# A change to a kernel

A Trainium2 kernel in raw Bass. Each change is traced through the code before it is run; then its result is given, and at the end why.

## The inputs

From the reference program:

~~~python
D_MODEL = 1024
BATCH = 1
SEQ = 1024
DEPTH = 1
N_Q_HEADS = 8
N_KV_HEADS = 2
HEAD_DIM = 64
WINDOW = 128
ATTN_BLOCK = WINDOW
ROPE_THETA = 10000.0
MLSTM_HEADS = 4
MLSTM_HEAD_DIM = 128
MLSTM_CHUNK = 64
CONV_WIDTH = 4
D_FF = -(-8 * D_MODEL // (3 * 256)) * 256
NORM_EPS = 1e-6
ATTN_Q_WIDTH = N_Q_HEADS * HEAD_DIM
ATTN_KV_WIDTH = N_KV_HEADS * HEAD_DIM
MLSTM_WIDTH = MLSTM_HEADS * MLSTM_HEAD_DIM
IN_SPLIT_SIZES = (ATTN_Q_WIDTH, ATTN_KV_WIDTH, ATTN_KV_WIDTH,
                  MLSTM_WIDTH, MLSTM_WIDTH, MLSTM_WIDTH, MLSTM_WIDTH,
                  MLSTM_HEADS, MLSTM_HEADS, D_MODEL, D_MODEL)
IN_WIDTH = sum(IN_SPLIT_SIZES)
RET_HEADS = 8
DSA_HEADS = 8
RET_WIDTH = RET_HEADS * HEAD_DIM
DSA_WIDTH = DSA_HEADS * HEAD_DIM
MIX_WIDTH = RET_WIDTH + DSA_WIDTH
IDX_HEADS = 8
IDX_DIM = 64
TOPK_MAX = 256
RET_CHUNK = 128
Q_BLOCK = 128
D_FF_2 = 2816
CONV_WIDTH_2 = 3
EPS = 1e-6
_drawn_inputs = setup_inputs
def setup_inputs(seed=0):
    out = dict(first_inputs(seed))
    for name, value in second_inputs(seed + 1).items():
        if name != "x":
            out[name + "_2"] = value
    return out
def setup_inputs(seed=0):
    import zlib
    import numpy as np
    out = dict(_drawn_inputs(seed))
    spreads = {}
    factors = {'conv_b': 8.0,
     'attn_sinks': 7.722,
     'mix_norm_post_2': 4.027,
     'ffn_norm_pre_2': 3.753,
     'ffn_norm_post_2': 5.511,
     'conv_b_2': 7.57}
    for name, (base, spread) in spreads.items():
        noise = np.random.default_rng([zlib.crc32(name.encode()), seed]).standard_normal(out[name].shape)
        drawn = base * np.exp(spread * noise) if base else spread * noise
        out[name] = __import__('jax').numpy.asarray(drawn.astype(out[name].dtype))
    for name, factor in factors.items():
        out[name] = (out[name] * factor).astype(out[name].dtype)
    return out
~~~

## The kernel

This version passes the check below. Parts that the changes do not touch are left out, as marked.

~~~python
import itertools
import numpy as np
from contextlib import ExitStack
import concourse.bass as bass
from concourse import mybir
F32 = mybir.dt.float32
R32 = mybir.dt.float32r
I32 = mybir.dt.int32
ALU = mybir.AluOpType
ACT = mybir.ActivationFunctionType
AX = mybir.AxisListType
P = 128
SEQ = 1024
D = 1024
TB = SEQ // P
KD = D // P
HALF = SEQ // 2
# ... lines 18 to 27 left out
OFF_RET, OFF_AQ, OFF_AKV, OFF_IQ, OFF_IK = 0, 2048, 2560, 2688, 3200
# ... lines 29 to 33 left out
        self.eng, self.sem, self.base, self.k, self.i, self.per = eng, sem, 0, 0, None, 0
    def start(self, i, per):
        self.base, self.k, self.i, self.per = self.base + self.k, 0, i, per
    def end(self, trips):
        assert self.k == self.per, (self.k, self.per)
        self.base, self.k, self.i = self.base + trips * self.per, 0, None
# ... lines 40 to 45 left out
        at = self.base + self.k
# ... lines 47 to 49 left out
        self.nc, self.dram, self.n, self.sems, self.cursor = nc, dram, 0, [], 0
        self.base = -(-nc.sbuf_base // 64) * 64
    def sem(self, name):
        self.n += 1
        self.sems.append(self.nc.alloc_semaphore(name=f"{name}_{self.n}"))
        return self.sems[-1]
# ... lines 56 to 59 left out
    def lay(self, kb, name, shape, dt=F32):
        self.n += 1
        return self.nc.alloc_sbuf_tensor_at(f"sb_{name}_{self.n}", shape, dt, offset=self.base + int(kb * 1024))
    def sb(self, scope, name, shape, dt=F32):
        at = self.cursor
# ... lines 65 to 70 left out
    core.cursor = min(core.cursor, at)
class Pair:
    def __init__(self, hi, lo):
        self.hi, self.lo = hi, lo
    def __getitem__(self, i):
        return Pair(self.hi[i], self.lo[i])
# ... lines 77 to 82 left out
    def tile(self, k, t):
        return self.parts[t // 4][:, k, t % 4 * P:(t % 4 + 1) * P]
def multiply(nc, out, stationary, moving, start, stop):
    nc.tensor.matmul(out, stationary.hi, moving.hi, start=start, stop=False)
    nc.tensor.matmul(out, stationary.hi, moving.lo, start=False, stop=False)
    return nc.tensor.matmul(out, stationary.lo, moving.hi, start=False, stop=stop)
# ... lines 89 to 92 left out
def in_chunks(eng, round_, chain=None, per=0):
# ... lines 94 to 108 left out
        wv = dr["w_ada"].rearrange("a (k p) n -> p (a k) n", p=P)
# ... lines 110 to 157 left out
        self.core, self.wt, self.acc, self.modc, self.cst, self.col = core, wt, acc, modc, cst, col
# ... lines 159 to 161 left out
        self.wv = core.dram["w_ada"].rearrange("a (k p) n -> p (a k) n", p=P)
# ... lines 163 to 195 left out
def norm_phase(core, x_sb, h, gain, shift, cst, ms, load=None):
# ... lines 197 to 201 left out
        y_ready, hi_done, root = core.sem("y_ready"), core.sem("hi_done"), core.sem("root")
        turned, val_ready, split_done = core.sem("turned"), core.sem("val_ready"), core.sem("split_done")
# ... lines 204 to 267 left out
        self.nc, self.cst, self.pos, self.cos, self.sin, self.zeros = core.nc, cst, pos, cos, sin, zeros
# ... lines 269 to 302 left out
def rows_phase(core, h, wv, chunks, cos, sin, cst, late=None):
# ... lines 304 to 311 left out
        raw_got = [core.sem(f"raw_got{k}") for k in range(KD)]
        hi_done, split_done, k_used = core.sem("hi_done"), core.sem("split_done"), core.sem("k_used")
        gemm_done, dve_read, act_read = core.sem("gemm_done"), core.sem("dve_read"), core.sem("act_read")
        rr_ready, turned, turn_out, own = core.sem("rr_ready"), core.sem("turned"), core.sem("turn_out"), core.sem("own")
        items = [(c, t) for c in range(len(chunks)) for t in range(TB)]
# ... lines 317 to 471 left out
        self.core, self.nc, self.cst, self.if_rows, self.b_i, self.b_f = core, core.nc, cst, if_rows, b_i, b_f
# ... lines 473 to 477 left out
        (self.turned, self.abs_ready, self.exp_out, self.ln_done, self.rows_ready, self.exp_done, self.g_turned) = (core.sem(n) for n in (
            "gates_turned", "abs_ready", "gate_exp", "ln_done", "gate_rows_ready", "gate_exps", "g_turned"))
# ... lines 480 to 528 left out
        for q, at in enumerate(LANES):
# ... lines 530 to 545 left out
def window_phase(core, at, h, wv, qT, kT, v, sink, yaT, taps, conv_bias, qkT, soT, gates_of, cst):
    nc, lay = core.nc, core.lay
# ... lines 548 to 560 left out
     pv_done, o_read, ot_done, ya_out, own, passed) = (core.sem(n) for n in (
        "tile_done", "base_done", "taps_done", "silu_done", "o_done", "hi_done", "split_done", "s_done", "s_read", "neg_ready", "sunk", "exp_done",
        "t_done", "t_out_act", "t_out_dve", "pv_done", "o_read", "ot_done", "ya_out", "own", "passed"))
    ps = lambda j: core.ps[:, 2 * j:2 * j + 2, :].rearrange("p b n -> p (b n)")
    column = lambda m: OFF_MQK + m * P if m < n_qk else OFF_MO + (m - n_qk) * P if m < M else OFF_GA
    with nc.Block() as block:
# ... lines 567 to 580 left out
        def _(pe):
            def steps(s, first, last):
                m, hf = s // 2, s % 2
                if first == 0:
                    if hf == 0:
                        pe.wait_ge(split_done, m + 1)
                    if m >= 2:
                        if m - 2 < n_qk:
                            pe.wait_ge(taps_done, m - 1)
                        else:
                            pe.wait_ge(o_done, m - 1 - n_qk)
                for k in range(first, last):
                    done = multiply(nc, core.ps[:, 2 * (m % 2) + hf, :], w[:, m % 2, k], h.half(k, hf), k == 0, k == KD - 1)
                if last == KD:
                    done.then_inc(mm_done, 1)
            def scores(u):
# ... lines 597 to 599 left out
                for q in range(4):
                    pair, base = (4 * g + q) // 2, HD * (q % 2)
# ... lines 602 to 703 left out
        def _(act):
# ... lines 705 to 723 left out
            def base(m):
# ... lines 725 to 754 left out
def split_tile(nc, pool, passed, hi_done, count, raw, w, done):
    pool.sem_inc(passed, 1)
    nc.gpsimd.tensor_scalar(w.hi, raw, 1.0, 0.0, ALU.mult, ALU.add).then_inc(hi_done, 1)
    pool.wait_ge(hi_done, count)
    nc.gpsimd.tensor_tensor(w.lo, raw, w.hi.bitcast(F32), ALU.subtract).then_inc(done, 1)
def recurrent_phase(core, at, h, wv, wba, wbm, qT, kT, v, R, gcol, dec, yaT, soT, w_norm, ya, ym, mT, spill, next_w, cst):
    nc, lay = core.nc, core.lay
# ... lines 762 to 777 left out
     ya_lo, ym_hi, ym_lo, own, passed) = (core.sem(n) for n in (
        "gate_done", "sig_done", "hi_done", "split_done", "wb_split", "br_done", "merged", "r_done", "s_done", "k_turned", "inter_done",
        "intra_done", "state_done", "w0_ready", "w_ready", "sw_ready", "kw_ready", "inter_out", "state_ready", "num_read", "h_ready",
        "centred", "squared", "sums", "rooted", "rows_ready", "h_turned", "y_out", "ya_hi", "ya_lo", "ym_hi", "ym_lo", "own", "passed"))
# ... lines 782 to 787 left out
    with nc.Block() as block:
# ... lines 789 to 826 left out
        def _(pool):
# ... lines 828 to 844 left out
            for st in range(STEPS):
# ... lines 846 to 848 left out
                T = at_step(st, 3, 2 * KD, KD + 1)
# ... lines 850 to 858 left out
        def _(pe):
            def gate(s, first, last):
# ... lines 861 to 866 left out
                for k in range(first, last):
                    done = multiply(nc, core.ps[:, hf, :], w[:, T % 2, k], h.half(k, hf), k == 0, k == KD - 1)
# ... lines 869 to 1049 left out
        def _(act):
# ... lines 1051 to 1057 left out
            def weights(n):
                act.wait_ge(w0_ready, n + 1)
                if n:
                    act.wait_ge(sw_ready, n)
                for hd in range(MH):
                    nc.scalar.activation(w1[:, hd], w0[:, hd], ACT.Exp, bias=gcol[:, n, 0, hd:hd + 1]).then_inc(w_ready, 1)
# ... lines 1064 to 1104 left out
class Up:
    def __init__(self, core, at, h, wg, wu, actT, next_w, conv=None):
        self.core, self.nc, self.h, self.sources, self.actT, self.conv = core, core.nc, h, (wg, wu), actT, conv
# ... lines 1108 to 1111 left out
        self.next_w, self.next_lo = next_w, core.lay(raw_at + 4, "next_lo", [P, D], R32)
# ... lines 1113 to 1120 left out
    def first_w(self, n):
# ... lines 1122 to 1137 left out
    def next_first(self):
# ... lines 1139 to 1154 left out
        nc, core, h = self.nc, self.core, self.h
        def first(n, hf, turned=()):
# ... lines 1157 to 1183 left out
    def act(self, act):
        nc, y = self.nc, self.y
        with act.Fori(0, self.rounds) as i:
            for j in range(2):
                act.wait_ge(self.act_done, i * 2 + (j + 1))
                if self.conv:
                    taps, bias = self.conv
                    at = lambda row, s: bass.ds(i * 2 + (row * 2 * FT + s * FT + j), 1)
                    for s in range(2):
                        act.wait_ge(self.mm_done, i * 4 + (2 * j + s + 3))
                        nc.scalar.activation(y[:, j, s], self.banks(j, s), ACT.Identity, scale=taps[:, at(2, s)],
                                             bias=bias[:, at(0, s)]).then_inc(self.base_done, 1)
# ... lines 1196 to 1203 left out
        chain = Chain(dve, self.own)
# ... lines 1205 to 1230 left out
class Closing:
    BANKS = [0, 1, 2, 3, 4, 5, 6, 7, 0, 1, 2, 3, 6, 7, 1, 3]
    def __init__(self, core, at, tile, kt, wv, gain, mix, x_dram, out_dram, cst, h=None, h_gain=None, h_shift=None, late_banks=(5, 7, 1, 3), first=None):
        self.core, self.nc, self.tile, self.kt, self.wv, self.gain, self.mix = core, core.nc, tile, kt, wv, gain, mix
        self.x_dram, self.out_dram, self.cst, self.h, self.h_gain, self.h_shift = x_dram, out_dram, cst, h, h_gain, h_shift
        lay = core.lay
# ... lines 1237 to 1239 left out
        self.late_banks, self.first = late_banks, first
# ... lines 1241 to 1284 left out
    def highs(self, u):
        return 2 * u - (1 if u and self.first else 0)
# ... lines 1287 to 1318 left out
    def sp(self, sp, ahead=None):
# ... lines 1320 to 1345 left out
        first, many = (0, 8) if u < self.kt else (8 + (u - self.kt) // self.kt * 4, 4)
        self.products(pe, u, range(first, first + many)).then_inc(self.k_done, 1)
    def products(self, pe, u, places):
# ... lines 1349 to 1353 left out
        for i in places:
# ... lines 1355 to 1362 left out
            done = multiply(nc, self.core.ps[:, self.BANKS[i], :], self.a[:, self.a_slot(u), t % 4 * P:(t % 4 + 1) * P], w, k == 0, k == kt - 1)
# ... lines 1364 to 1473 left out
    def shape(self, act, n):
# ... lines 1475 to 1478 left out
        self.nc.scalar.activation(self.value(n), self.core.ps[:, self.turn_bank(n), :], ACT.Identity, scale=self.h_gain[:, k:k + 1],
                                  bias=self.h_shift[:, k:k + 1] if self.h_shift is not None else 0.0).then_inc(self.val_ready, 1)
# ... lines 1481 to 1517 left out
        nc, at = self.nc, slice(4 * half, 4 * half + 4)
# ... lines 1519 to 1526 left out
        chain = Chain(pool, self.summed)
# ... lines 1528 to 1548 left out
def close_and_up(core, closing, up):
    with core.nc.Block() as block:
# ... lines 1551 to 1573 left out
        def _(pool):
# ... lines 1575 to 1577 left out
            pool.sem_inc(up.split_done, 2)
# ... lines 1579 to 1581 left out
def close_last(core, closing):
    with core.nc.Block() as block:
# ... lines 1584 to 1597 left out
        def _(act):
            closing.act(act)
# ... lines 1600 to 1606 stand in the diff
    early = COS = 2 * TB * HD
    raw = [lay(base + 4 + 2 * n, f"iq_raw{n}", [P, W]) for n in range(3)]
    wi = Pair(lay(base + 10.5, "iq_w_hi", [P, KD, W], R32), lay(base + 26.5, "iq_w_lo", [P, KD, W], R32))
    ws_raw = lay(base + 70.75, "small_raw", [P, KD, WS])
    ws = Pair(lay(base + 42.5, "small_hi", [P, KD, WS], R32), lay(base + 49, "small_lo", [P, KD, WS], R32))
    rr, turned_by = lay(base + 77, "rotated", [P, 2, W]), lay(base + 83, "rope_sin", [P, W])
    rs = lay(base + 81, "rotated_keys", [P, 2, 4 * HD])
    m1, m2 = lay(base + 85, "key_cos", [P, 2, HD]), lay(base + 85.5, "key_sin", [P, 2, HD])
    q_rows = lay(base + 70.75, "iq_rows", [P, RH, 2, HD], R32)
# ... lines 1616 to 1618 left out
    items = [(I_, 2), (I_, 3)] + [(S_, t) for t in range(TB)] + [(I_, t) for t in range(4, TB)]
    number = {what: n for n, what in enumerate(items)}
    bank = lambda n: (0, 2, 1)[n % 3]
# ... lines 1622 to 1624 left out
    place = {what: n for n, what in enumerate(turns)}
    turn_bank = lambda m: (3, 4, 5)[m % 3] if m < 12 else 3
# ... lines 1627 to 1632 stand in the diff
        "s_done", "relu_done", "added", "own"))
    rotated = {what: n for n, what in enumerate(items)}
    with nc.Block() as block:
        @block.sync
        def _(sp):
            def ahead(u):
                v = u - kt
                if v == 16:
                    sp.wait_ge(closing.a_lo, kt)
                    sp.dma_start(tables[:, 0:COS], tables_dram[:, 0:COS]).then_inc(tables_got, 16)
                if v in range(18, 34, 2):
# ... lines 1644 to 1646 left out
                    sp.dma_start(raw[k % 3][:, :], wv[:, k, OFF_IQ:OFF_IK]).then_inc(raw_got[k % 3], 16)
            closing.sp(sp, ahead)
            sp.wait_ge(closing.k_done, 3 * kt)
            sp.dma_start(ws_raw[:, :, 0:2 * HD], wv[:, :, OFF_AKV:OFF_IQ]).then_inc(small_got, 16)
            sp.dma_start(ws_raw[:, :, 2 * HD:WS], wv[:, :, OFF_IK:W2]).then_inc(small_got, 16)
# ... lines 1652 to 1657 stand in the diff
            def before(n):
                c, t = items[n]
                if n == 2:
                    pe.wait_ge(closing.squared, closing.square_no(14))
                if n >= 3:
                    pe.wait_ge(dve_read, n - 2)
                    if items[n - 3][0] == S_:
                        pe.wait_ge(act_read, 2 * (items[n - 3][1] + 1))
            def steps(n, first, last):
                c, t = items[n]
                for k in range(first, last):
                    if n == 0:
                        pe.wait_ge(wi_lo, k + 1)
                    if (c, t) == (S_, 0):
                        pe.wait_ge(ws_lo, k + 1)
                    w, wide = ((wi, W), (ws, WS))[c]
                    done = multiply(nc, core.ps[:, bank(n), 0:wide], h.tile(k, t), w[:, k], k == 0, k == KD - 1)
                if last == KD:
                    done.then_inc(gemm_done, 1)
# ... lines 1677 to 1681 left out
            def turn(c, t, a=0):
# ... lines 1683 to 1688 left out
                if c == S_:
                    pe.wait_ge(rr_ready, number[c, t] + 1)
# ... lines 1691 to 1772 left out
        def _(dve):
# ... lines 1774 to 1779 left out
            def rope(n):
                c, t = items[n]
                dve.wait_ge(gemm_done, n + 1)
# ... lines 1783 to 1862 left out
        def _(act):
            def ahead(u):
                if u - kt in range(20, 36, 2):
                    k = (u - kt - 20) // 2
                    act.wait_ge(raw_got[k % 3], 16 * (k // 3 + 1))
                    nc.scalar.activation(wi.hi[:, k, :], raw[k % 3][:, :], ACT.Copy).then_inc(wi_hi, 1)
            def parts_high(t):
                act.wait_ge(rr_ready, number[I_, t] + 1)
# ... lines 1871 to 1874 left out
                nc.scalar.activation(q_rows[:, :, 0, :], rr[:, t % 2, :].rearrange("p (h e) -> p h e", e=HD), ACT.Copy).then_inc(q_hi, 1)
# ... lines 1876 to 1886 left out
            def copies(t):
                n = number[S_, t]
                act.wait_ge(dve_read, n + 1)
                nc.scalar.activation(av[:, t, :], core.ps[:, bank(n), HD:2 * HD], ACT.Copy).then_inc(act_read, 1)
                nc.scalar.activation(iw[:, t, :], core.ps[:, bank(n), 3 * HD:WS], ACT.Copy, scale=TINY).then_inc(act_read, 1)
# ... lines 1892 to 1941 left out
        def _(pool):
            def parts_low(t):
                pool.wait_ge(q_hi, t - 1)
                nc.gpsimd.tensor_tensor(q_rows[:, :, 1, :], rr[:, t % 2, :].rearrange("p (h e) -> p h e", e=HD),
                                        q_rows[:, :, 0, :].bitcast(F32), ALU.subtract).then_inc(q_lo, 1)
# ... lines 1947 to 1951 left out
            parts_low(2)
            for n in range(KD, 2 * KD):
# ... lines 1954 to 1959 stand in the diff
NP_ = len(PICKED)
SUMMED = tuple(range(NP_ - 4, NP_))
# ... lines 1962 to 1964 left out
class TopK:
    def __init__(self, core, scope, bias, tops):
        self.core, self.nc, self.bias, self.tops = core, core.nc, bias, tops
        self.cand, self.later, self.fell = (core.sb(scope, n, [P, NP_], I32) for n in ("cand", "later", "fell"))
        self.sign, self.cnt, self.need = (core.sb(scope, n, [P, NP_]) for n in ("sign", "cnt", "need"))
        at = core.cursor
# ... lines 1971 to 1993 left out
    def cut_rows(self, act):
        for j in range(NP_):
            act.wait_ge(self.signed, j + 1)
            high = self.rows(j).bitcast(mybir.dt.bfloat16).rearrange("p (n two) -> p n two", two=2)[:, :, 1:2]
            self.nc.scalar.activation(mask_of(self.tops, j).unsqueeze(2), high, ACT.Copy).then_inc(self.cut, 1)
    def compared(self, j, n):
        return mask_of(self.tops, j) if n < TOP_STEPS else self.rows(j)
    def compare(self, dve, chain, n):
        nc, at = self.nc, self.value(self.cand)
        if n == 0:
            dve.wait_ge(self.cut, NP_)
# ... lines 2005 to 2019 left out
    def decide(self, dve, chain, n):
        nc = self.nc
        dve.wait_ge(chain.sem, chain.base + chain.k)
# ... lines 2023 to 2045 left out
    def mark(self, pool, j):
        nc, e = self.nc, self.span(self.eq, j)
        pool.wait_ge(self.chosen, j + 1)
        nc.gpsimd.tensor_tensor(e, e, self.span(self.gt, j), ALU.add).then_inc(self.marked, 1)
        pool.wait_ge(self.marked, 2 * j + 1)
        nc.gpsimd.tensor_scalar(self.rows(j), e, -1.0, -NEG, ALU.add, ALU.mult).then_inc(self.marked, 1)
class Retention:
    def __init__(self, core, scope, mixT, qT, v_d, k_d, kr, vr, gr, sw, cst):
        self.core, self.nc, self.cst, self.mixT, self.qT = core, core.nc, cst, mixT, qT
# ... lines 2055 to 2088 left out
        nc, ps, vr = self.nc, self.core.ps, self.heads(self.vr[:, r % 2, :])
# ... lines 2090 to 2147 left out
    def gated(self, dve, chain, r, act_read, silu_at):
# ... lines 2149 to 2159 left out
        dve.sem_inc(self.st_ready, 1)
# ... lines 2161 to 2165 left out
Q_, K_, V_, G_, A_ = range(5)
STEPS = [max(n - 1, 0) for n in range(4 * TB)] + [BITS] * 11
class Sparse:
    def __init__(self, core, at, small_at, q_tiles, k_parts, av, bias, attT, cst, marked):
        lay = core.lay
        self.core, self.nc, self.q_tiles, self.k_parts, self.av, self.bias, self.attT, self.cst = core, core.nc, q_tiles, k_parts, av, bias, attT, cst
# ... lines 2172 to 2191 left out
        for at in range(0, SPAN[t], HALF):
# ... lines 2193 to 2226 left out
    def turn_rows(self, pe, t):
        pe.wait_ge(self.o_ready, t + 1)
        if t:
            pe.wait_ge(self.at_out, t)
        for j in range(4):
            last = self.nc.tensor.transpose(self.core.ps[:, self.out_bank(t), j * P:(j + 1) * P], self.ob[:, t % 4, 2 * j:2 * j + 2, :], self.cst["ident"])
        last.then_inc(self.ot_done, 1)
    def maximum(self, dve, chain, u):
# ... lines 2235 to 2238 left out
        bank = self.score_bank(u)
# ... lines 2240 to 2242 left out
        dve.sem_inc(self.s_free, 1)
# ... lines 2244 to 2283 left out
        self.nc.scalar.activation(self.attT[:, :, t * P:(t + 1) * P], self.core.ps[:, self.out_bank(t), :].rearrange("p (j q) -> p j q", q=P),
                                  ACT.Copy).then_inc(self.at_out, 1)
# ... lines 2286 to 2292 stand in the diff
    N = len(items)
    W = 512
    with ExitStack() as scope:
        top = TopK(core, scope, bias, tops)
        w = Pair(core.sb(scope, "w_hi", [P, KD, W], R32), core.sb(scope, "w_lo", [P, KD, W], R32))
        raw, rr = core.sb(scope, "w_raw", [P, 4, W]), core.sb(scope, "rotated", [P, 2, W])
        turned_by = core.sb(scope, "rope_sin", [P, W])
        ret = retention_of(core, scope)
        att = sparse_of(top.marked)
        bank = lambda n: n % 3 if n < A_ * TB else n % 2
        next_got, next_hi, next_done, passed = (core.sem(n) for n in ("next_got", "next_hi", "next_done", "passed"))
        raw_got = [core.sem(f"raw_got{k}") for k in range(4)]
        spilled = [core.sem(f"spilled{j}") for j in range(2)]
        (hi_done, lo_done, k_used, gemm_done, dve_read, act_read, rr_ready, turned, turn_out, own,
         q_hi, q_lo, q_turned, q_out) = (core.sem(n) for n in ("hi_done", "lo_done", "k_used", "gemm_done", "dve_read", "act_read", "rr_ready", "turned",
# ... lines 2308 to 2314 left out
        roped, rows_no = [0], [0]
# ... lines 2316 to 2318 left out
        def product(eng, n):
# ... lines 2320 to 2322 left out
            else:
                eng.wait_ge(gemm_done, c * (TB - 1) + t + 1)
        def row_slot_free(eng, n):
# ... lines 2326 to 2333 left out
            elif c == K_ and t < 2:
                eng.wait_ge(turned, place[Q_, TB - 2 + t] + 1)
            else:
                eng.wait_ge(spilled[m % 2], 16 * ((m - 2 - TB) // 2 + 1))
        with nc.Block() as block:
            @block.sync
            def _(sp):
                def weights(c, first, last):
                    for k in range(first, last):
                        n = c * KD + k
# ... lines 2344 to 2350 stand in the diff
                        if c == K_:
                            sp.wait_ge(rr_ready, roped[n])
                        else:
                            sp.wait_ge(act_read, t + 1)
                        sp.dma_start(spill[c - K_][0, t * P:(t + 1) * P, :], rr[:, rows_no[n - 1] % 2, :]).then_inc(spilled[rows_no[n - 1] % 2], 16)
                    if n == N:
                        break
                    c, t = items[n]
                    if (c, t) == (V_, 5) or c == G_ and 0 < t < TB - 1:
                        if c == V_:
                            sp.wait_ge(top.masked, TOP_STEPS * len(SUMMED) + 1)
# ... lines 2362 to 2367 left out
                sp.wait_ge(k_used, (A_ + 1) * KD)
                sp.dma_start(next_raw, next_w).then_inc(next_got, 16)
            @block.tensor
            def _(pe):
                def steps(n, first, last):
                    c, t = items[n]
# ... lines 2374 to 2380 stand in the diff
                            done.then_inc(gemm_done, 1)
                def turn_rows(n):
                    c, t = items[n]
                    pe.wait_ge(rr_ready, roped[n + 1])
                    for j in range(4):
                        last = nc.tensor.transpose(core.ps[:, 3, j * P:(j + 1) * P], rr[:, rows_no[n] % 2, j * P:(j + 1) * P], cst["ident"])
                    return last
# ... lines 2388 to 2397 left out
                def attending(n, t):
                    first, second = EARLY[t] if t in EARLY else ((), ())
# ... lines 2400 to 2415 left out
                def unit(u):
                    if (u + 2) % RH == 0 and u + 2 < TB * RH:
                        pe.wait_ge(q_out, (u + 2) // RH + 1)
                    if u + 2 == 4 * RH:
                        pe.wait_ge(dve_read, roped[N])
# ... lines 2421 to 2427 left out
                def bank_free(n):
                    last = n - 3 if items[n][0] != A_ else n - 2
                    if n >= 3:
                        if items[last][0] in (V_, G_):
                            pe.wait_ge(act_read, last - 2 * TB + 1)
                        else:
                            pe.wait_ge(dve_read, roped[last + 1])
                def pair(n, first, last):
                    for k in range(first, last):
                        steps(n, k, k + 1)
                        steps(n + 1, k, k + 1)
                for n, (c, t) in enumerate(items):
# ... lines 2440 to 2468 left out
                    elif c == A_:
                        if t < 3:
                            turn_free((G_, TB - 3 + t))
                            ret.turn_outputs(pe, TB - 3 + t).then_inc(turned, 1)
                        if t == 0:
                            ret.outputs(pe, TB - 1)
                        if t == 0:
# ... lines 2476 to 2486 stand in the diff
                    unit(u)
                    if u in (16, 20):
                        turn_parts(TB - 2 + (u == 20))
                    if u == 23:
                        pe.wait_ge(dve_read, roped[N])
# ... lines 2492 to 2496 left out
            def _(dve):
                chain = Chain(dve, own)
                ret.begin(dve, chain)
                top.begin(dve, chain)
                def rope(n):
                    c, t = items[n]
# ... lines 2503 to 2508 stand in the diff
                    hi = sin[:, t:t + 1, HD // 2:HD].to_broadcast([P, RH, HD // 2])
                    chain.note(nc.vector.tensor_tensor(a, src, co, ALU.mult))
# ... lines 2511 to 2518 stand in the diff
                    elif n and items[n - 1][0] == G_:
                        ret.gated(dve, chain, items[n - 1][1], act_read, TB + items[n - 1][1] + 1)
                for n in range(N + 1):
                    for at, s in enumerate(range(STEPS[n], STEPS[n + 1])):
                        top.compare(dve, chain, s)
# ... lines 2524 to 2531 left out
                    if n < N and items[n][0] == G_:
                        ret.decay(dve, items[n][1])
# ... lines 2534 to 2541 stand in the diff
                        top.add_up(dve, chain, j)
                    for u in first[1:]:
                        att.rows_of(dve, chain, u)
                    if j in range(NP_):
                        top.choose(dve, chain, j)
                    for u in second[0:1]:
                        att.rows_of(dve, chain, u)
                    if j == -1:
                        dve.wait_ge(turned, place[G_, TB - 3] + 1)
                    if j + 1 in range(NP_):
                        top.above_at(dve, chain, j + 1)
                    for u in second[1:]:
                        att.rows_of(dve, chain, u)
                for u in range(LATE, TB * RH):
                    att.rows_of(dve, chain, u)
# ... lines 2557 to 2569 stand in the diff
                        ret.age(pool, r - 1)
                        ret.roots(pool, r - 1)
# ... lines 2572 to 2586 stand in the diff
                pool.wait_ge(next_done, 1)
            @block.scalar
            def _(act):
# ... lines 2590 to 2596 stand in the diff
                def turn_done(what):
                    act.wait_ge(turned, place[what] + 1)
# ... lines 2599 to 2603 left out
                def parts_high(t):
                    act.wait_ge(rr_ready, roped[A_ * TB + t + 1])
                    if t:
                        act.wait_ge(q_turned, t)
                    nc.scalar.activation(q_rows[:, :, 0, :], rr[:, rows_no[A_ * TB + t] % 2, :].rearrange("p (h e) -> p h e", e=HD),
                                         ACT.Copy).then_inc(q_hi, 1)
                def parts_out(t):
# ... lines 2611 to 2617 stand in the diff
                    if c == G_:
                        turn_done((K_, t))
                        ret.keys_out().then_inc(turn_out, 1)
                        if t >= 3:
                            turn_done((G_, t - 3))
# ... lines 2623 to 2636 left out
                    if c == V_:
                        product(act, n)
                        row_slot_free(act, n)
                        nc.scalar.activation(rr[:, rows_no[n] % 2, :], core.ps[:, n % 3, :], ACT.Copy).then_inc(act_read, 1)
                    if c == G_:
                        product(act, n)
                        if t >= 3:
                            act.wait_ge(turned, place[G_, t - 3] + 1)
# ... lines 2645 to 2647 left out
                    first, second = EARLY[n - A_ * TB] if n - A_ * TB in EARLY else ((), ())
# ... lines 2649 to 2653 left out
                    for u in second[0:1]:
                        att.probs_of(act, u)
                    if 0 <= n - 2 - A_ * TB < TB - 2:
# ... lines 2657 to 2663 stand in the diff
                        att.probs_of(act, u)
                for u in range(LATE, TB * RH):
# ... lines 2666 to 2679 left out
    out, at = {}, 0
# ... lines 2681 to 2684 left out
def block_kernel(nc, dram, out, const_names, ret_names):
    tile_of = lambda w: w.rearrange("a (k p) n -> p (a k) n", p=P)
# ... lines 2687 to 2689 left out
    H, FREE, X = 7.5, 7.5 + 64, 7.5 + 160
    with ExitStack() as ctx:
        core = Core(nc, dram)
        core.ps = ctx.enter_context(nc.psum_tensor("psum", [P, 8, 512], F32))
        lay = core.lay
# ... lines 2695 to 2705 left out
        cst = {**views(consts, const_names), "ones": ones[:, :]}
# ... lines 2707 to 2712 left out
        w_in, w_in_2 = tile_of(dram["w_in"]), tile_of(dram["w_in_2"])
        cos, sin = lay(FREE + 32.5, "cos", [P, TB, HD]), lay(FREE + 34.5, "sin", [P, TB, HD])
# ... lines 2715 to 2736 left out
        window_phase(core, dict(raw=FREE + 98, w=w_tiles, y=FREE + 106, sc=FREE + 114, pr=FREE + 122, pT=FREE + 130, mask=FREE + 32.5), h, w_in,
                     qT, kT, v, sink, yaT, col("conv_w"), col("conv_b"), qkT, soT,
                     lambda: Gates(core, [FREE + a for a in (122, 126, 130, 32.5, 62, 61.25)], if_rows, bif[:, 0:1], bif[:, 1:2], cst,
                                   lane, R, gcol, dec, v_rows[:, :, :, MD:MD + 1]), cst)
# ... lines 2741 to 2743 left out
        recurrent_phase(core, dict(raw=FREE + 98, w=w_tiles, wb_raw=FREE + 32.5, wb=FREE + 52.5, sg=(FREE + 62, FREE + 134.25), work=FREE + 122, sq=FREE + 52.5),
# ... lines 2745 to 2747 left out
                        nc.dram_tensor("gates_kept", [2 * KD, P, HALF], F32, kind="Internal").ap(), tile_of(dram["w_out"])[:, 0, :], cst)
# ... lines 2749 to 2758 left out
        tables = lay(FREE, "tables", [P, wide_of(ret_names)])
        tab = views(tables, ret_names)
        cos, sin = (tab[n].rearrange("p (t e) -> p t e", t=TB) for n in ("cos2", "sin2"))
        cst2 = {**cst, **tab}
        closing = Closing(core, dict(raw=H + 32, w=H + 40, gain=H + 56, small=H + 60, a=(FREE + 88, FREE + 128), val=FREE + 11, x=(H, None)),
                          lambda k, hf: actT[:, hf, k, :], FT, tile_of(dram["w_ffn_down"]), post[:, 1], rows, stream[0], stream[1], cst,
                          h, col("mix_norm_pre_2"), None, late_banks=(6, 7), first=up.next_first())
        bias = lay(FREE + 42.5, "bias", [P, sum(SPAN)])
# ... lines 2767 to 2773 stand in the diff
        kr, vr = (lay(FREE + 26.5 + 4 * n, name, [P, 2, RH * HD]) for n, name in enumerate(("k_rows", "v_rows2")))
        gr = [lay(FREE + kb, f"gate_rows{n}", [P, RH * HD]) for n, kb in enumerate((34.5, 36.5, 79.375))]
        sw = lay(FREE + 38.5, "scores", [P, 2, 4, P])
        spill = [nc.dram_tensor(f"spill{n}", [1, SEQ, RH * HD], F32, kind="Internal").ap() for n in range(2)]
        q_rows = lay(FREE + 4, "q_rows", [P, RH, 2, HD], R32)
        q_tiles = [lay(FREE + at, f"q_tile{n}", [P, RH, P], R32) for n, at in enumerate((26.5, 30.5, 34.5, 38.5, 113.375, 117.375, 127.375, 131.375))]
        work_at(FREE + 70.75)
        attT = lay(FREE + 96, "attended", [P, 4, SEQ])
        next_raw = lay(H + 32, "next_raw", [P, 2, HALF])
        next_first = Pair(lay(FREE + 81.5, "next_hi", [P, 2, HALF], R32), lay(FREE + 85.5, "next_lo", [P, 2, HALF], R32))
# ... lines 2784 to 2790 stand in the diff
                          tile_of(dram["w_out_2"]), col("mix_norm_post_2"), lay(FREE + 26.5, "rows_mid2", [P, TB, D]),
                          stream[1], stream[2], cst, h, col("ffn_norm_pre_2"), None, first=next_first[:, :])
        w_up = tile_of(dram["w_up_2"])
        up = Up(core, (FREE + 96, FREE + 112, FREE + 120, FREE + 74.5), h, w_up[:, :, 0:FF], w_up[:, :, FF:2 * FF], actT,
                tile_of(dram["w_down_2"])[:, 0, :], (col("conv_w_2"), col("conv_b_2")))
# ... lines 2796 to 2802 left out
def shape_constants():
# ... lines 2804 to 2816 left out
    cos, sin = np.cos(ang), np.sin(ang)
# ... lines 2818 to 2829 left out
def kernel(**inputs):
# ... lines 2831 to 2845 left out
    dram = {n: nc.dram_tensor(f"in_{n}", a.shape, _mybir.dt.from_np(a.dtype), kind="ExternalInput").ap() for n, a in arrays.items()}
# ... lines 2847 to 2850 left out
~~~

## The check

Each version is built for the chip and then run in the instruction-level simulator with its race detector on. The run must end, and the outputs must be finite and agree with the reference within bounds. A version can fail by a data race, a semaphore race, a deadlock, NaN or inf, wrong values, a read of memory that it has not written, or a refusal by the build. The simulator fills memory that was never written with NaN and refuses most reads of bytes that still belong to an earlier tile. The race detector takes semaphore waits and drains, with what follows from them, as order. Queue order serves between TensorE's matmuls and transposes, except in the row-tile case below; on another engine it does not order a compute instruction's write after an earlier compute instruction's read, whatever the distance. It also counts as data races, when nothing orders them, two engines on one PSUM bank and 32-partition quadrant, reads included; two matmuls from different row tiles of one tiling mode into one bank and quadrant; and two Pool instructions in which different Q7 cores both read or both write the same 16 partitions, the cores being counted from each operand's start partition. A wait on an engine's compute instruction covers its earlier compute instructions. Most reads of SBUF or PSUM bytes last written under another tensor's name are refused, padding included.

## Change 1, to the kernel above

~~~diff
--- before.py
+++ after.py
@@ -1600,7 +1600,7 @@
         @block.gpsimd
         def _(pool):
             closing.pool(pool)
-def scores_phase(core, closing, h, wv, base, tables, tables_dram, cos, sin, cst, k_hi, k_lo, av, iw, bias):
+def scores_phase(core, closing, h, wv, base, tables, tables_dram, cos, sin, cst, k_hi, k_lo, av, iw, bias, first_raw, first_w):
     nc, lay = core.nc, core.lay
     W, WS = 512, 2 * HD + HD + RH
     kt = closing.kt
@@ -1627,6 +1627,7 @@
     parts_no = {what: n for n, what in enumerate(w for w in turns if w[0] == I_)}
     raw_got = [core.sem(f"iq_raw_got{n}") for n in range(3)]
     small_got, tables_got, rest_got = core.sem("small_got"), core.sem("tables_got"), core.sem("rest_got")
+    first_got, first_hi, first_done, passed = (core.sem(n) for n in ("first_got", "first_hi", "first_done", "passed"))
     (wi_hi, wi_lo, ws_hi, ws_lo, gemm_done, dve_read, act_read, rr_ready, q_hi, q_lo, turned, turn_hi, keys_out, parts_out_done, s_done, relu_done, added,
      own) = (core.sem(n) for n in (
         "wi_hi", "wi_lo", "ws_hi", "ws_lo", "item_done", "dve_read", "act_read", "rr_ready", "iq_hi", "iq_lo", "parts_turned", "turn_hi", "keys_out", "parts_out",
@@ -1652,6 +1653,8 @@
             closing.store(sp, 1)
             sp.wait_ge(wi_lo, KD)
             sp.dma_start(tables[:, COS:], tables_dram[:, COS:]).then_inc(rest_got, 16)
+            sp.wait_ge(gemm_done, len(items))
+            sp.dma_start(first_raw[:, :, :], wv[:, 0:2, OFF_RET:OFF_RET + W]).then_inc(first_got, 16)
             sp.wait_ge(rest_got, 16)
         @block.tensor
         def _(pe):
@@ -1954,6 +1957,9 @@
                 closing.high(pool, n)
             for t in range(3, TB):
                 parts_low(t)
+            pool.wait_ge(first_got, 16)
+            split_tile(nc, pool, passed, first_hi, 1, first_raw[:, :, :], first_w[:, :, :], first_done)
+            pool.wait_ge(first_done, 1)
 SPAN = [(t + 1) * P for t in range(TB)]
 AT = [sum(SPAN[:t]) for t in range(TB)]
 PICKED = range(TOPK // P, TB)
@@ -2286,7 +2292,7 @@
 EARLY = {4: ((), (0, 1)), 5: ((2, 3), (4, 5)), 6: ((6, 7), (8, 9)), 7: ((10, 11), (12, 13))}
 LATE = 14
 ROWS_AFTER = {23: 0, 25: 1, 27: 2, 33: 3, 41: 4, 49: 5, 57: 6}
-def spread_phase(core, h, wv, cos, sin, cst, bias, retention_of, spill, q_rows, q_tiles, tops, sparse_of, next_w, next_raw, next_first):
+def spread_phase(core, h, wv, cos, sin, cst, bias, retention_of, spill, q_rows, q_tiles, tops, sparse_of, first_w, next_w, next_raw, next_first):
     nc = core.nc
     starts = [OFF_RET, OFF_RET + 512, OFF_RET + 1024, OFF_RET + 1536, OFF_AQ]
     items = [(c, t) for c in range(5) for t in range(TB)]
@@ -2344,7 +2350,7 @@
                         if n >= 4:
                             sp.wait_ge(lo_done, n - 3)
                         sp.dma_start(raw[:, n % 4, :], wv[:, k, starts[c]:starts[c] + W]).then_inc(raw_got[n % 4], 16)
-                weights(0, 0, KD)
+                weights(0, 2, KD)
                 for n in range(N + 1):
                     if n and items[n - 1][0] in (K_, V_):
                         c, t = items[n - 1]
@@ -2374,7 +2380,7 @@
                     for k in range(first, last):
                         if t == 0:
                             pe.wait_ge(lo_done, c * KD + k + 1)
-                        done = multiply(nc, core.ps[:, bank(n), :], h.tile(k, t), w[:, k], k == 0, k == KD - 1)
+                        done = multiply(nc, core.ps[:, bank(n), :], h.tile(k, t), first_w[:, k] if c == Q_ and k < 2 else w[:, k], k == 0, k == KD - 1)
                         if t == TB - 1:
                             done.then_inc(k_used, 1)
                         elif k == KD - 1:
@@ -2476,11 +2482,21 @@
                             pair(n, 0, KD)
                         if t >= 2:
                             attending(n, t)
-                    elif c == Q_ or t > 1:
+                    elif c == Q_ and t == 0:
+                        steps(0, 0, 2)
+                        steps(1, 0, 2)
+                        pair(0, 2, KD - 2)
+                        steps(0, KD - 2, KD)
+                        steps(1, KD - 2, KD)
+                    elif c == Q_ and t == 2:
+                        steps(n, 0, 4)
+                        turn_rows(0).then_inc(turned, 1)
+                        steps(n, 4, KD)
+                    elif t > 1:
                         steps(n, 0, KD)
                     elif t == 0:
                         pair(n, 0, KD)
-                    if n and items[n - 1][0] == Q_:
+                    if n > 1 and items[n - 1][0] == Q_:
                         turn_free(items[n - 1])
                         turn_rows(n - 1).then_inc(turned, 1)
                 for u in range(LATE, TB * RH):
@@ -2503,6 +2519,8 @@
                     product(dve, n)
                     src = core.ps[:, bank(n), :].rearrange("p (h e) -> p h e", e=HD)
                     row_slot_free(dve, n)
+                    if roped[n]:
+                        dve.wait_ge(rr_ready, roped[n])
                     a, b = (x.rearrange("p (h e) -> p h e", e=HD) for x in (rr[:, rows_no[n] % 2, :], turned_by[:, :]))
                     co = cos[:, t:t + 1, :].to_broadcast([P, RH, HD])
                     lo = sin[:, t:t + 1, 0:HD // 2].to_broadcast([P, RH, HD // 2])
@@ -2511,8 +2529,8 @@
                     chain.note(nc.vector.tensor_tensor(b[:, :, 0:HD // 2], src[:, :, HD // 2:HD], lo, ALU.mult))
                     chain(nc.vector.tensor_tensor(b[:, :, HD // 2:HD], src[:, :, 0:HD // 2], hi, ALU.mult))
                     dve.sem_inc(dve_read, 1)
-                    chain(nc.vector.tensor_tensor(a, a, b, ALU.add))
-                    dve.sem_inc(rr_ready, 1)
+                    if c == A_:
+                        nc.vector.tensor_tensor(a, a, b, ALU.add).then_inc(rr_ready, 1)
                 def beside(n):
                     if n and items[n - 1][0] in (Q_, K_, A_):
                         rope(n - 1)
@@ -2534,8 +2552,8 @@
                     r = n - 1 - G_ * TB
                     if 0 <= r < TB:
                         ret.scaled(dve, r)
-                    j = n - A_ * TB - 2
-                    first, second = EARLY[j + 2] if j + 2 in EARLY else ((), ())
+                    j = n - A_ * TB - 1
+                    first, second = EARLY[j + 1] if j + 1 in EARLY else ((), ())
                     for u in first[0:1]:
                         att.rows_of(dve, chain, u)
                     if j in range(NP_):
@@ -2557,13 +2575,26 @@
                 att.scaled(dve, chain, TB - 1)
             @block.gpsimd
             def _(pool):
-                def lows(c):
-                    for k in range(KD):
+                def add_turned(n):
+                    pool.wait_ge(dve_read, roped[n + 1])
+                    a = rr[:, rows_no[n] % 2, :]
+                    nc.gpsimd.tensor_tensor(a, a, turned_by[:, :], ALU.add).then_inc(rr_ready, 1)
+                def lows(c, first=0, last=KD):
+                    for k in range(first, last):
                         n = c * KD + k
                         pool.wait_ge(hi_done, n + 1)
                         nc.gpsimd.tensor_tensor(w.lo[:, k, :], raw[:, n % 4, :], w.hi[:, k, :].bitcast(F32), ALU.subtract).then_inc(lo_done, 1)
-                for c in range(4):
-                    lows(c)
+                pool.sem_inc(hi_done, 2)
+                pool.sem_inc(lo_done, 2)
+                lows(Q_, 2)
+                for c in (Q_, K_):
+                    for t in range(TB - 2):
+                        add_turned(c * TB + t)
+                    lows(c + 1, 0, 4)
+                    add_turned(c * TB + TB - 2)
+                    lows(c + 1, 4, KD)
+                    add_turned(c * TB + TB - 1)
+                lows(G_)
                 for r in range(TB):
                     ret.decays(pool, r, turned, place[K_, r])
                     if r:
@@ -2572,15 +2603,14 @@
                 lows(A_)
                 ret.age(pool, TB - 1)
                 ret.roots(pool, TB - 1)
-                for n in range(A_ * TB + 1, N + 2):
-                    t = n - 1 - A_ * TB
+                for t in range(TB):
+                    n = A_ * TB + t + 1
+                    if t in range(NP_):
+                        top.mark(pool, t)
                     if t < TB:
                         pool.wait_ge(q_hi, t + 1)
                         nc.gpsimd.tensor_tensor(q_rows[:, :, 1, :], rr[:, (rows_no[n - 1]) % 2, :].rearrange("p (h e) -> p h e", e=HD),
                                                 q_rows[:, :, 0, :].bitcast(F32), ALU.subtract).then_inc(q_lo, 1)
-                    j = n - A_ * TB - 2
-                    if j in range(NP_):
-                        top.mark(pool, j)
                 pool.wait_ge(top.marked, 2 * NP_)
                 pool.wait_ge(next_got, 16)
                 split_tile(nc, pool, passed, next_hi, 1, next_raw, next_first, next_done)
@@ -2590,7 +2620,7 @@
                 def highs(c, first, last):
                     for k in range(first, last):
                         n = c * KD + k
-                        act.wait_ge(raw_got[n % 4], 16 * (n // 4 + 1))
+                        act.wait_ge(raw_got[n % 4], 16 * (n // 4 + n % 4 // 2))
                         if c:
                             act.wait_ge(k_used, (c - 1) * KD + k + 1)
                         nc.scalar.activation(w.hi[:, k, :], raw[:, n % 4, :], ACT.Copy).then_inc(hi_done, 1)
@@ -2611,7 +2641,7 @@
                     act.wait_ge(q_turned, t + 1)
                     src = core.ps[:, 2:4, :].rearrange("p b (h q) -> p (b h) q", q=P)
                     nc.scalar.activation(q_tiles[t][:, :, :], src, ACT.Copy).then_inc(q_out, 1)
-                highs(0, 0, KD)
+                highs(0, 2, KD)
                 top.cut_rows(act)
                 for n in range(N):
                     c, t = items[n]
@@ -2657,7 +2687,7 @@
                         parts_out(n - 2 - A_ * TB)
                     if 0 <= n - 1 - A_ * TB < TB - 1:
                         parts_high(n - 1 - A_ * TB)
-                    j = n - A_ * TB - 1
+                    j = n - A_ * TB
                     if j in range(NP_):
                         top.sum_above(act, j)
                     for u in second[1:]:
@@ -2767,7 +2797,9 @@
         k_hi, k_lo = ([lay(FREE + a, f"{name}_{kind}", [P, SEQ], R32) for name, a in (("ak", a), ("ik", b))]
                       for kind, a, b in (("hi", 64.5, 128), ("lo", 60.5, 132)))
         av, iw = lay(FREE + 68.5, "av", [P, TB, HD]), lay(FREE + 70.5, "iw", [P, TB, RH])
-        scores_phase(core, closing, h, w_in_2, FREE, tables, dram["tables"], cos, sin, cst2, k_hi, k_lo, av, iw, bias)
+        first_w = Pair(*(lay(FREE + at, name, [P, 2, HALF], R32) for name, at in (("first_hi", 4), ("first_lo", 38.5))))
+        scores_phase(core, closing, h, w_in_2, FREE, tables, dram["tables"], cos, sin, cst2, k_hi, k_lo, av, iw, bias,
+                     lay(FREE + 10.5, "first_raw", [P, 2, HALF]), first_w)
         k_parts = Pair(k_hi[0][:, :], k_lo[0][:, :])
         retT = lay(FREE + 10.5, "mixed", [P, 2, 4, HALF])
         rqT = lay(FREE + 10.5, "rqT", [P, 2, 4, HALF])
@@ -2784,7 +2816,7 @@
         spread_phase(core, h, w_in_2, cos, sin, cst2, bias,
                      lambda core, scope: Retention(core, scope, retT, rqT, spill[1], spill[0], kr, vr, gr, sw, cst2),
                      spill, q_rows, q_tiles, lay(FREE + 26.5, "tops", [P, AT[TB - 1] + SPAN[TB - 1] - AT[PICKED[0]]], mybir.dt.bfloat16), lambda marked: Sparse(core, H, FREE + 135.5, q_tiles, k_parts, av, bias, attT, cst2, marked),
-                     tile_of(dram["w_out_2"])[:, 0, :].rearrange("p (c n) -> p c n", c=2), next_raw[:, :, :], next_first[:, :])
+                     first_w, tile_of(dram["w_out_2"])[:, 0, :].rearrange("p (c n) -> p c n", c=2), next_raw[:, :, :], next_first[:, :])
         core.renew_sems()
         closing = Closing(core, dict(raw=H + 32, w=H + 40, gain=H + 56, small=H + 60, a=(FREE + 58.5, FREE + 66.5), val=FREE + 90.5, x=(H, FREE + 2.5)),
                           lambda k, hf: retT[:, hf, k, :] if k < 4 else attT[:, k - 4, hf * HALF:(hf + 1) * HALF], KD,
~~~

### Trace

1. Hunks in order.
 - `scores_phase`: two new parameters, `first_raw` and `first_w`, and semaphores `first_got`, `first_hi`, `first_done`, `passed`.
 - SP in scores: a load of `first_raw` after `gemm_done`, placed between the `tables[:, COS:]` load and `wait_ge(rest_got, 16)`.
 - Pool in scores: `split_tile` into `first_w`.
 - `spread_phase`: a new parameter. SP and ACT skip k = 0, 1 of `Q_`; PE takes `first_w` for them; Q items 0 to 2 are reordered.
 - DVE: `rope` leaves the final add of `Q_`/`K_` to Pool, with a new `rr_ready` wait; `top` index j moves one item earlier.
 - Pool: `add_turned`, preloaded `hi_done`/`lo_done`, interleaved `lows`, a new order for `mark`.
 - ACT: new `raw_got` count, `highs(0, 2, KD)`, `sum_above` one item earlier.
 - Layout: `first_hi` at FREE+4, `first_lo` at FREE+38.5, `first_raw` at FREE+10.5.

2. Sizes. [P, 2, HALF] of 4-byte elements is 2·512·4 = 4096 bytes. So `first_hi` is [FREE+4, FREE+8), `first_lo` is [38.5, 42.5) and `first_raw` is [10.5, 14.5) KiB.

3. `first_raw` lies over `wi.hi` (`base + 10.5`, 16 KiB). Can the load overwrite a product still reading? SP waits `gemm_done` at `len(items)`, and PE's last increment follows all products. PE itself had waited for `wi_lo`, so ACT's writes and DVE's reads of `wi.hi` are also behind it.

4. `first_lo` lies over the tail of `wi.lo` [26.5, 42.5). Pool writes it after `first_got`, which follows the same `gemm_done`. In the next phase `sw` uses 38.5. Its writers are in left-out retention lines, so that end cannot be closed fully. `bias` begins at 42.5 and is not touched.

5. `first_hi` lies over `raw[0]` and `raw[1]` (`lay(base + 4 + 2 * n`, 2 KiB each). Their readers are ACT and DVE for `wi`, finished by `wi_lo >= KD`. That side is ordered.

6. What else lies at FREE+4? `tables = lay(FREE, "tables", [P, wide_of(ret_names)])` and `early = COS = 2 * TB * HD` = 2·8·64 = 1024 floats, exactly 4096 bytes. `scores_phase` gets base = FREE. So `tables[:, COS:]` starts at byte FREE+4 KiB, the first byte of `first_hi`. The slice is not empty, since it has its own load and semaphore. Its wait `sp.wait_ge(wi_lo, KD)` fits: it is the wait that frees `raw`, at the same place.

7. Is the load of `tables[:, COS:]` ordered before Pool's write of `first_w.hi`? SP's order is: issue rest (`rest_got`), wait `gemm_done`, issue first (`first_got`), wait `rest_got`. Pool waits only `first_got` at 16. The Trainium skill's DMA page says two DMAs of one queue are not ordered in completion, and that only the full increment shows all data landed. `first_got` is not the rest load's own semaphore. `gemm_done` comes from PE, whose printed waits do not name `rest_got`. Pool's printed lines hold no `rest_got` wait either. Some Pool and PE lines are left out, but SP's wait at the end is the printed consumer. Two writes to the same bytes, one by DMA and one by Pool, therefore have no printed wait on `rest_got` between them.

8. Even if the rest load landed first, the bytes from FREE+4 would become `first_hi`. `cst2` views of that part are handed to `Retention`, which runs after `Q_`. Any read of those columns would then find another tensor's bytes. `q_rows` at FREE+4 is written only from the `A_` items (`parts_high`), when most retention work is past. `first_hi` is written before the phase begins, so that later reuse does not help.

9. Counts in spread. `raw_got` at n = 2: 16·(0+1) = 16; n = 3: 16; n = 4: slot 0, 16·(1+0) = 16, its first load; n = 6: 16·(1+1) = 32; n = 39: slot 3, 16·(9+1) = 160, loads 3, 7, ..., 39 being ten. These hold.

10. Preloads: `pool.sem_inc(hi_done, 2)` and `lo_done` by 2, then `lows(Q_, 2)` waits `hi_done >= 3`. That needs ACT's first high. SP at n = 4 waits `lo_done >= 1`, met by the preload; slot 0 was never used. At n = 6 it waits for 3, the low of n = 2, which frees slot 2. Right.

11. PE: item 0 and item 1 each run k = 0..1, 2..5, 6..7, with starts at k = 0 and stops at 7, in banks 0 and 1. Item 1 has no branch of its own and is not issued twice. At t = 2, `turn_rows(0)` needs the first add; then `n > 1` avoids turning it again. Item 2 uses bank 2 and the turn uses bank 3, so the open group is not disturbed.

12. `rope` for n: `dve.wait_ge(rr_ready, roped[n])` holds DVE off `turned_by` until Pool has added the previous one. `add_turned` waits `dve_read` at `roped[n + 1]`, which follows the chained multiplies. For `A_`, DVE adds itself with the increment on the instruction. All operands are in SBUF, legal on Pool.

13. Could Pool block? For Q it adds t = 0..5, then `lows(K_, 0, 4)` needs ACT highs, which need `k_used` 1..4 from item 7. Item 7 waits `bank_free`: `dve_read` through item 4, whose reads need only adds up to 3. PE runs item 7 before `turn_rows(6)`. So no cycle in printed lines; ACT's placing of `highs` is left out.

14. `mark` on Pool waits `chosen`, and `choose` moved one item earlier on DVE together with `sum_above` on ACT. The left-out parts of `TopK` prevent a full check; nothing printed contradicts it.

15. Ranking. The overlap of `first_hi` with `tables[:, COS:]` is byte-exact, and the rest load's own semaphore has no wait before Pool's write, so a data race is likely met first, in `scores_phase`. The refused or wrong table read in retention would come later. A left-out Pool wait on `rest_got` is the only thing that would turn this into a stale-name read. The forecast is a data race.

Verdict before the run: it fails with a data race (chance of passing: 9 in 100).

### Result

The version read memory that it had not written, or went out of bounds.

~~~text
RuntimeError: Attempt to read data for sbuf tensor sb_tables_277_8439 (id: 117) accessed memory that's potentially conflicting with
  - sb_first_hi_331_8460 (line 62, 
~~~

## Trying a fix

Step 8 found it: sb_tables_277_8439 is read where sb_first_hi_331_8460, at FREE + 4, overwrote it; the message is cut after "line 62". The split needs 4 KiB off `tables`. FREE + 81.375 likely equals the idle `w.hi[:, 0:2]`.

~~~diff
--- before.py
+++ after.py
@@ -2798,5 +2798,5 @@
                       for kind, a, b in (("hi", 64.5, 128), ("lo", 60.5, 132)))
         av, iw = lay(FREE + 68.5, "av", [P, TB, HD]), lay(FREE + 70.5, "iw", [P, TB, RH])
-        first_w = Pair(*(lay(FREE + at, name, [P, 2, HALF], R32) for name, at in (("first_hi", 4), ("first_lo", 38.5))))
+        first_w = Pair(*(lay(FREE + at, name, [P, 2, HALF], R32) for name, at in (("first_hi", 81.375), ("first_lo", 38.5))))
         scores_phase(core, closing, h, w_in_2, FREE, tables, dram["tables"], cos, sin, cst2, k_hi, k_lo, av, iw, bias,
                      lay(FREE + 10.5, "first_raw", [P, 2, HALF]), first_w)
~~~

The write leaves `tables` alone. In the scores phase it lands on `rs`, `turned_by` and `m1`, whose printed uses precede the last `rr_ready` that ACT awaits. `highs(1, ...)` waits for `k_used` before reusing the bytes. The place of `w.hi` is inferred: raw at 113.375 would match `q_tiles`, and the work tensors before it are left out. A wrong inference gives a race, but the agreement of several addresses makes passing likelier than not. Chance of passing: 66 in 100.

The patched version passed the check.

The pass confirms that `first_hi` at FREE + 81.375 meets no live tensor, and it cures the fault; the patched version was not run on a chip. It adds no wait and gives up no part of the change. That the range equals `w.hi[:, 0:2]` was a guess at left-out lines, and the pass does not prove it. The forecast also spoke of printed uses of `rs`, `turned_by` and `m1` in the scores phase, but only their allocations are printed there; that their uses come before the last `rr_ready` rests on left-out lines as well. The printed lines show no other place to mend.

## Why change 1 failed

The rule comes from the check: most reads of bytes last written under another tensor's name are refused. The table's later columns reach the next phase through `cst2`, and the read that was refused is likely one of `Retention`'s, whose lines are left out.

The old tenants of these bytes were protected. `raw` was finished by `sp.wait_ge(wi_lo, KD)` before the load, and `q_rows` is written only from the `A_` items, likely after the last table read.

A chip would be harmed too: by the code, weight values would stand where constants are read, with no error raised (not run).

The trace in hindsight. Steps 6 and 8 reached the cause, down to the byte and the later reader. Step 15 ranked it wrongly. It put the race of step 7 first and said that only a further wait on `rest_got` would leave a stale-name read.

The two writers share the bytes whichever lands last. With Pool last, a read of `tables` is refused. Pool's write follows the rest load, since each engine's increment for `first_got` lands after that engine's earlier writes, so the refusal needs no particular schedule, and two live tensors on the same bytes should have pointed to a refused read.

The message does not report the race of step 7, and no run shows it as a race. The patched version does not have the overlap, since its `first_hi` no longer meets the table.

To carry over. When a new buffer is laid at a fixed offset, compute the byte range of every tensor still to be read there, slices loaded separately included. If both tensors are read after both writes, with no write between, and the writes are ordered, expect a refused read whichever write comes last.
